# A change to a kernel

A Trainium2 kernel in Tile for eight cores. Each change is traced through the code before it is run; then its result is given, and at the end why.

## The inputs

From the reference program:

~~~python
D_MODEL = 2048
BATCH = 1
SEQ = 512
DEPTH = 1
CHUNK = 64
Q_BLOCK = 2 * CHUNK
POOL_WIDTH = D_MODEL // 2
POOL_WINDOWS = (2, 4, 8, 16)
POOL_GROUPS = len(POOL_WINDOWS)
POOL_GROUP_WIDTH = POOL_WIDTH // POOL_GROUPS
SB_WIDTH = D_MODEL - POOL_WIDTH
SB_HEAD_DIM = 128
SB_HEADS = SB_WIDTH // SB_HEAD_DIM
MIX_WIDTH = POOL_WIDTH + SB_WIDTH
IN_PROJ_WIDTH = POOL_WIDTH + 3 * SB_WIDTH
D_FF = 4 * D_MODEL
DEEPNORM_ALPHA = (2.0 * DEPTH) ** 0.25
DEEPNORM_BETA = (8.0 * DEPTH) ** -0.25
LN_EPS = 1e-5
kernel_name = "hybrid_pool_stickbreaking_deepnorm_block"
_drawn_inputs = setup_float32
def setup_float32(seed: int = 0) -> dict:
    key = jax.random.key(0)
    ks = jax.random.split(key, 16)
    f32 = jnp.float32
    x = jax.random.normal(ks[0], (BATCH, SEQ, D_MODEL), f32)
    ln_in_g = 1.0 + 0.02 * jax.random.normal(ks[1], (D_MODEL,), f32)
    ln_in_b = 0.02 * jax.random.normal(ks[2], (D_MODEL,), f32)
    w_in = jax.random.normal(ks[3], (DEPTH, D_MODEL, IN_PROJ_WIDTH), f32) * D_MODEL ** -0.5
    w_pool = jax.random.normal(ks[4], (DEPTH, POOL_GROUPS, POOL_GROUP_WIDTH, POOL_GROUP_WIDTH), f32) * POOL_GROUP_WIDTH ** -0.5
    pool_scale = 1.0 + 0.02 * jax.random.normal(ks[5], (DEPTH, POOL_GROUPS, POOL_GROUP_WIDTH), f32)
    w_out = jax.random.normal(ks[6], (DEPTH, MIX_WIDTH, D_MODEL), f32) * (MIX_WIDTH ** -0.5 * DEEPNORM_BETA)
    ln1_g = 1.0 + 0.02 * jax.random.normal(ks[7], (DEPTH, D_MODEL), f32)
    ln1_b = 0.02 * jax.random.normal(ks[8], (DEPTH, D_MODEL), f32)
    w_ff1 = jax.random.normal(ks[9], (DEPTH, D_MODEL, D_FF), f32) * D_MODEL ** -0.5
    b_ff1 = 0.02 * jax.random.normal(ks[10], (DEPTH, D_FF), f32)
    w_ff2 = jax.random.normal(ks[11], (DEPTH, D_FF, D_MODEL), f32) * (D_FF ** -0.5 * DEEPNORM_BETA)
    b_ff2 = 0.02 * jax.random.normal(ks[12], (DEPTH, D_MODEL), f32)
    ln2_g = 1.0 + 0.02 * jax.random.normal(ks[13], (DEPTH, D_MODEL), f32)
    ln2_b = 0.02 * jax.random.normal(ks[14], (DEPTH, D_MODEL), f32)
    return {"x": x, "ln_in_g": ln_in_g, "ln_in_b": ln_in_b, "w_in": w_in,
            "w_pool": w_pool, "pool_scale": pool_scale, "w_out": w_out,
            "ln1_g": ln1_g, "ln1_b": ln1_b, "w_ff1": w_ff1, "b_ff1": b_ff1,
            "w_ff2": w_ff2, "b_ff2": b_ff2, "ln2_g": ln2_g, "ln2_b": ln2_b}
def setup_float32(seed=0):
    import zlib
    import numpy as np
    out = dict(_drawn_inputs(seed))
    spreads = {}
    factors = {'pool_scale': 8.0,
     'ln1_g': 2.709,
     'ln1_b': 2.765,
     'b_ff1': 4.694,
     'b_ff2': 18.186,
     'ln2_g': 7.614,
     'ln2_b': 7.713,
     'ln_in_b': 6.111}
    for name, (base, spread) in spreads.items():
        noise = np.random.default_rng([zlib.crc32(name.encode()), seed]).standard_normal(out[name].shape)
        drawn = base * np.exp(spread * noise) if base else spread * noise
        out[name] = __import__('jax').numpy.asarray(drawn.astype(out[name].dtype))
    for name, factor in factors.items():
        out[name] = (out[name] * factor).astype(out[name].dtype)
    return out
def setup_inputs():
    return {k: jnp.asarray(v).astype(jnp.bfloat16) for k, v in setup_float32(0).items()}
~~~

## The kernel

This version passes the check below.

~~~python
import numpy as np
import concourse.bass as bass
import concourse.tile as tile
from concourse import mybir
BF = mybir.dt.bfloat16
F32 = mybir.dt.float32
ACT = mybir.ActivationFunctionType
ALU = mybir.AluOpType
ALPHA = 2.0 ** 0.25
EPS = 1e-5
GROUPS = [list(range(8))]
ALL8 = ("core_a", "core_b", "hbm")
def input_shard_spec():
    return {
        "x": (None, ALL8, None),
        "w_pool": (None, ("core_a", "core_b"), None, None),
        "pool_scale": (None, ("core_a", "core_b"), None),
        "w_out": (None, None, ALL8),
        "w_ff1": (None, None, ALL8),
        "b_ff1": (None, ALL8),
        "w_ff2": (None, None, ALL8),
    }
def _pool_table():
    rc = np.zeros((8, 17), np.float32)
    for c in range(8):
        w = 2 << (c // 2)
        rc[c, 0:16] = w / np.minimum(256 * (c % 2) + np.arange(16) + 1, w)
        rc[c, 16] = 1.0 / w
    return rc
def kernel(tc, ins, outs):
    nc = tc.nc
    PE, V, S, G, SP = nc.tensor, nc.vector, nc.scalar, nc.gpsimd, nc.sync
    out = outs[0]
    rc_d = nc.inline_tensor(_pool_table(), name="tab_rc")
    def dep(inst, on, sync=True):
        tc.add_manual_dep(
            inst.ins, on.ins.name,
            mybir.DependencyInfo(
                mybir.DependencyClass.Sync if sync else mybir.DependencyClass.NoSync,
                mybir.DependencyReason.DATA),
            reason="gate")
    from contextlib import ExitStack
    with ExitStack() as es:
        sb = es.enter_context(tc.tile_pool(name="sb", bufs=1))
        psp = es.enter_context(tc.tile_pool(name="psp", bufs=8, space=bass.MemoryType.PSUM))
        cur = [sb]
        def T(shape, dt, name):
            return cur[0].tile(shape, dt, name=name)
        def P(name, dt=F32):
            n = 512 if dt == F32 else 1024
            return psp.tile([128, n], dt, name=name, tag="ps")
        hT = T([128, 4, 9, 4, 64], BF, "hT")
        HN, PN, AN = 4 * 9 * 4 * 64, 8 * 2 * 256, 8 * 256
        big = T([128, HN + PN + 2 * AN], BF, "big")
        hTm = big[:, 0:HN].rearrange("p (i s f) -> p i s f", i=4, s=9)
        hT = hTm.rearrange("p i s (t k) -> p i s k t", k=4)
        poolT = big[:, HN:HN + PN].rearrange("p (r c t) -> p r c t", r=8, c=2)
        attnT = [big[:, HN + PN + c * AN:HN + PN + (c + 1) * AN].rearrange("p (r t) -> p r t", r=8) for c in range(2)]
        fT0 = T([128, 8, 8, 256], BF, "fT0")
        fall = [fT0[:], big[:, 0:64 * 256].rearrange("p (r j t) -> p r j t", r=8, j=8)]
        RT = [[T([128, 8, 258], BF, f"RT{c}{d}") for d in range(2)] for c in range(2)]
        og = [RT[t // 2][t % 2][:, :, 0:256] for t in range(4)]
        st1 = [T([128, 8, 2, 6], F32, f"st1{c}") for c in range(2)]
        st2 = [T([128, 8, 1 + t // 3, 6], F32, f"st2{t}") for t in range(4)]
        wo = T([128, 16, 256], BF, "wo")
        w1 = T([128, 16, 1024], BF, "w1")
        cb = T([128, 384], BF, "cb")
        prmT = T([128, 74], F32, "prmT")
        ones = T([128, 272], F32, "ones")
        ha = T([128, 2, 512], F32, "ha")
        hg = T([128, 2, 512], F32, "hg")
        epsb = T([128, 1], F32, "epsb")
        prm_g1 = T([128, 2], F32, "prm_g1")
        shared = [big[:], fT0[:]] + [RT[c][d][:] for c in range(2) for d in range(2)]
        shared += [s[:] for s in st1 + st2]
        es.enter_context(tc.manual_schedule())
        cc = es.enter_context(tc.collective(replica_groups=GROUPS, shared_outs=shared, sems=28))
        sems = list(cc.sems)
        def bcast(dst, src, pat, kind="repeat"):
            sem = sems.pop(0)
            inc = cc.remote_dma_broadcast_einops(dst, src, remote_sem=sem, **{kind: pat})
            cc.wait_inc(sem, inc, acquire=[dst])
        def bcast_on(sem, dst, src, pat):
            return cc.remote_dma_broadcast_einops(dst, src, remote_sem=sem, repeat=pat)
        early_cm = tc.tile_pool(name="early", bufs=1)
        early = early_cm.__enter__()
        tmp_cm = tc.tile_pool(name="tmp", bufs=2)
        tmp = tmp_cm.__enter__()
        cur[0] = early
        xs = T([128, 1024], BF, "xs")
        xd = ins["x"][0, :, :]
        wp = T([128, 2, 256], BF, "wp")
        S.preload_act_table_set("natural_log_exp_and_others")
        for p in range(2):
            SP.dma_start(out=xs[:, p * 512:(p + 1) * 512], in_=xd.rearrange("t (h p f) -> p h t f", h=2, p=2)[p])
        prm = T([32, 128], BF, "prm")
        for r0, nm in ((0, "ln_in_g"), (16, "ln_in_b")):
            (SP if r0 == 0 else G).dma_start(out=prm[r0:r0 + 16, :], in_=ins[nm][:].rearrange("(k p) -> k p", p=128))
        SP.dma_start(out=wp[:], in_=ins["w_pool"][0, 0, :, :].rearrange("(c p) n -> p c n", p=128))
        ident, ntri, negm = cb[:, 0:128], cb[:, 128:256], cb[:, 256:384]
        pairm = ha[:, 0, 0:128]
        def select(o, op, base, fill):
            G.affine_select(out=o, in_=o, compare_op=op, fill=fill, base=base, pattern=[[-1, 128]], channel_multiplier=1)
        G.memset(pairm, 0.0)
        for base in (0, 64, -64):
            select(pairm, ALU.not_equal, base, 1.0 / 2048)
        G.memset(ident, 0.0)
        select(ident, ALU.not_equal, 0, 1.0)
        apid = S.partition_id()
        wq = T([128, 16, 128], BF, "wq")
        win = ins["w_in"][0, :, :].rearrange("(k p) n -> p k n", p=128)
        prm2 = T([42, 128], BF, "prm2")
        for k in (0, 8):
            S.dma_start(out=wq[:, k:k + 8, :], in_=win[:, k:k + 8, bass.ds(1024 + apid * 128, 128)])
        warm = T([128, 512], BF, "warm")
        V.memset(warm[:], 0.0)
        nones = T([128, 128], BF, "nones")
        V.memset(nones[:], -1.0)
        V.memset(ones[:], 1.0)
        G.memset(hTm[:, :, 0:1, :], 0.0)
        G.memset(ntri, -1.0)
        select(ntri, ALU.is_ge, 0, 0.0)
        G.memset(negm, -1e30)
        select(negm, ALU.is_ge, 0, 0.0)
        wk = T([128, 16, 128], BF, "wk")
        wv = T([128, 16, 128], BF, "wv")
        wu = T([128, 16, 256], BF, "wu")
        spid = SP.partition_id()
        def load_cols(dst, col, n, parts=2, q=SP):
            st_ = 16 // parts
            return [q.dma_start(out=dst[:, i * st_:(i + 1) * st_, :], in_=win[:, i * st_:(i + 1) * st_, bass.ds(col, n)])
                    for i in range(parts)]
        def load_wu(k0, on=None):
            d = SP.dma_start(out=wu[:, k0:k0 + 4, :], in_=win[:, k0:k0 + 4, bass.ds((spid // 2) * 256, 256)])
            if on is not None:
                dep(d, on)
        load_wu(0)
        load_wu(8)
        for r0, nm in ((0, "ln1_g"), (16, "ln1_b")):
            SP.dma_start(out=prm2[r0:r0 + 16, :], in_=ins[nm][0, :].rearrange("(k p) -> k p", p=128))
        SP.dma_start(out=prm2[32:40, :], in_=ins["b_ff1"][0, :].rearrange("(k p) -> k p", p=128))
        SP.dma_start(out=prm2[40:42, :], in_=ins["pool_scale"][0, 0, :].rearrange("(k p) -> k p", p=128))
        V.memset(epsb[:], EPS)
        def rpow(o, var, e):
            S.activation(o, var, ACT.Ln, bias=epsb[:, 0:1])
            S.activation(o, o, ACT.Exp, scale=e)
        wps = P("warmps")
        def warmup(n):
            for _ in range(n):
                PE.matmul(wps[:], warm[:, 0:128], warm[:], start=True, stop=True)
        mv = T([128, 2, 3], F32, "mv")
        V.memset(mv[:, 0, 2:3], 0.0)
        xn = T([128, 1024], BF, "xn")
        S.activation(xn[:, 0:512], xs[:, 0:512], ACT.Square, accum_out=mv[:, 0, 1:2])
        S.activation(xn[:, 512:896], xs[:, 512:896], ACT.Square, accum_out=mv[:, 1, 1:2])
        xj = wv[:].rearrange("p k n -> p (k n)")
        for p in range(2):
            xp = slice(p * 512, p * 512 + 512)
            V.tensor_scalar(xj[:, xp], xs[:, xp], 1.0, 0.0, ALU.mult, ALU.add, accum_out=mv[:, p, 0:1])
        V.scalar_tensor_tensor(xj[:, 1024:1152], xs[:, 896:1024], 1.0, xs[:, 896:1024], ALU.mult, ALU.mult, accum_out=mv[:, 1, 2:3])
        sps = P("sps")
        for p in range(2):
            PE.matmul(sps[:, 0:3], pairm, mv[:, p, :], start=p == 0, stop=p == 1)
        warmup(1)
        pps = P("pps", BF)
        PE.transpose(pps[:, 0:32], prm[:], ident[0:32, 0:32])
        warmup(2)
        m0 = T([128, 1], F32, "m0")
        r0 = T([128, 1], F32, "r0")
        V.tensor_scalar(m0[:], sps[:, 0:1], sps[:, 0:1], sps[:, 1:2], ALU.mult, ALU.subtract)
        V.tensor_scalar(r0[:], sps[:, 2:3], m0[:, 0:1], 0.0, ALU.subtract, ALU.max)
        V.tensor_copy(m0[:], sps[:, 0:1])
        rpow(r0[:], r0[:], -0.5)
        for p0, p1 in ((0, 256), (256, 1024)):
            V.tensor_scalar(xn[:, p0:p1], xs[:, p0:p1], m0[:, 0:1], r0[:, 0:1], ALU.subtract, ALU.mult)
        V.tensor_copy(prmT[:, 0:32], pps[:, 0:32])
        hsend = [T([128, 64, 4], BF, f"hsend{i}") for i in range(4)]
        for i in range(4):
            for b in range(2):
                tp = P(f"tp{i}{b}", BF)
                PE.transpose(tp[:, 0:128], xn[:, (2 * i + b) * 128:(2 * i + b + 1) * 128], ident)
                for h in range(2):
                    k = 8 * h + 2 * i + b
                    dst, src = hsend[i][:, :, 2 * h + b], tp[:, h * 64:h * 64 + 64]
                    if b == 0:
                        V.tensor_scalar(dst, src, prmT[:, k:k + 1], prmT[:, 16 + k:17 + k], ALU.mult, ALU.add)
                    else:
                        hs = S.activation(dst, src, ACT.Identity, bias=prmT[:, 16 + k:17 + k], scale=prmT[:, k:k + 1])
            bcast(hTm[:, i, 1:9, :], hsend[i][:].rearrange("p t k -> p (t k)"), "R p f -> S p R f")
            if i == 0:
                warmup(1)
            if i == 2:
                load_wu(4, hs)
        warmup(5)
        load_wu(12, hs)
        load_cols(wk, 2048 + spid * 128, 128)
        rct = T([128, 17], F32, "rct")
        SP.dma_start(out=rct[:], in_=rc_d[bass.ds(spid, 1), :].to_broadcast([128, 17]))
        load_cols(wv, 3072 + spid * 128, 128)
        SP.dma_start(out=wo[:], in_=ins["w_out"][0, :, :].rearrange("(k p) n -> p k n", p=128))
        w1v = ins["w_ff1"][0, :, :].rearrange("(k p) n -> p k n", p=128)
        def load_w1(q, on=None, ks=range(2)):
            for k in ks:
                d = SP.dma_start(out=w1[:, 8 * k:8 * k + 8, q * 256:(q + 1) * 256],
                                 in_=w1v[:, 8 * k:8 * k + 8, q * 256:(q + 1) * 256])
                if on is not None:
                    dep(d, on)
        def each_k():
            n_ = 0
            for i in range(4):
                for h in range(2):
                    for b in range(2):
                        yield n_, 8 * h + 2 * i + b, i, 2 * h + b
                        n_ += 1
        def proj(ps, w, ns=range(16), by_k=True):
            for n_, (_, k, i, kk) in enumerate(sorted(each_k(), key=lambda e: e[by_k])):
                if n_ in ns:
                    PE.matmul(ps[:], w[:, k, :], hT[:, i, 1:9, kk, :], start=n_ == 0, stop=n_ == 15)
        qps = P("qps")
        ups = [P("ups0"), P("ups1")]
        vpid = V.partition_id()
        hf4 = (vpid & 1) * 4
        hW = T([128, 4, 4, 272], BF, "hW")
        qT = T([128, 512], BF, "qT")
        kT = T([128, 512], BF, "kT")
        def gather_h(i):
            V.tensor_copy(hW[:, i, :, 0:16], hT[:, i, bass.ds(hf4, 1), :, 48:64].rearrange("p r k t -> p (r k) t"))
            V.tensor_copy(hW[:, i, :, 16:272].rearrange("p k (r t) -> p k r t", r=4),
                          hT[:, i, bass.ds(hf4 + 1, 4), :, :].rearrange("p r k t -> p k r t"))
        def proj_u(i):
            for n_, k, i_, kk in each_k():
                for c in range(2):
                    if i_ == i:
                        PE.matmul(ups[c][:, 0:272], wu[:, k, c * 128:(c + 1) * 128], hW[:, i, kk, :], start=n_ == 0,
                                  stop=n_ == 15)
        for i in range(4):
            proj(qps, wq, range(4 * i, 4 * i + 4), by_k=False)
            gather_h(i)
            if i < 2:
                proj_u(i)
        S.mul(qT[:], qps[:], 128.0 ** -0.5)
        for i in (2, 3):
            proj_u(i)
        pps2 = P("pps2", BF)
        PE.transpose(pps2[:, 0:42], prm2[:], ident[0:42, 0:42])
        V.tensor_copy(prmT[:, 32:74], pps2[:, 0:42])
        cs = T([128, 2, 272], F32, "cs")
        dif = T([128, 2, 256], F32, "dif")
        dfT = T([128, 2, 256], BF, "dfT")
        woff = nc.s_assert_within(16 - (2 << (vpid // 2)), 0, 14, skip_runtime_bounds_check_because="partition_id is 0..7")
        for c in range(2):
            V.tensor_tensor_scan(cs[:, c, :], ones[:], ups[c][:, 0:272], 0.0, ALU.mult, ALU.add)
        V.tensor_tensor(dif[:], cs[:, :, 16:272], cs[:, :, bass.ds(woff, 256)], ALU.subtract)
        V.tensor_tensor(dif[:, :, 0:16], dif[:, :, 0:16], rct[:, 0:16].unsqueeze(1).to_broadcast([128, 2, 16]), ALU.mult)
        for c in range(2):
            V.scalar_tensor_tensor(dfT[:, c, :], dif[:, c, :], rct[:, 16:17], ups[c][:, 16:272], ALU.mult, ALU.subtract)
        kps = P("kps")
        proj(kps, wk)
        S.copy(kT[:], kps[:])
        yps = P("yps")
        for c2 in range(2):
            for c in range(2):
                PE.matmul(yps[:, c2 * 256:(c2 + 1) * 256], wp[:, c, c2 * 128:(c2 + 1) * 128], dfT[:, c, :],
                          start=c == 0, stop=c == 1)
        yp = T([128, 2, 256], BF, "yp")
        for c2 in range(2):
            ypi = V.tensor_scalar(yp[:, c2, :], yps[:, c2 * 256:(c2 + 1) * 256], prmT[:, 72 + c2:73 + c2], None, ALU.mult)
        bcast(poolT, yp[:], "R p c t -> S p R c t")
        load_w1(0, ypi)
        load_w1(1, ypi, range(1))
        vps = P("vps")
        def proj_v(tb):
            for n_, (_, k, i, kk) in enumerate(sorted(each_k(), key=lambda e: e[1])):
                PE.matmul(vps[:, tb * 128:(tb + 1) * 128], hT[:, i, 1 + 2 * tb:3 + 2 * tb, kk, :], wv[:, k, :],
                          start=n_ == 0, stop=n_ == 15)
        proj_v(0)
        W = [512, 384, 256, 128]
        zps, sp, na = [P(f"z{kb}") for kb in range(4)], [None] * 4, [None] * 4
        for kb in (3, 2, 1, 0):
            PE.matmul(zps[kb][:, 0:W[kb]], kT[:, kb * 128:(kb + 1) * 128], qT[:, kb * 128:512], start=True, stop=False)
            PE.matmul(zps[kb][:, 0:128], ident, negm, start=False, stop=True)
        for tb in range(1, 4):
            proj_v(tb)
        nas = [dif[:].rearrange("p a b -> p (a b)"), cs[:].rearrange("p a b -> p (a b)")[:, 0:384]]
        for kb in (3, 2, 1, 0):
            na[kb] = nas[kb] if kb < 2 else T([128, W[kb]], F32, f"na{kb}")[:]
            sp[kb] = warm if kb == 0 else T([128, W[kb]], BF, f"sp{kb}")
            V.tensor_scalar(na[kb], zps[kb][:, 0:W[kb]], 20.0, None, ALU.min)
        for kb in (3, 2):
            S.activation(na[kb], na[kb], ACT.Exp)
        for kb in (3, 2, 1, 0):
            S.activation(na[kb], na[kb], ACT.Ln, bias=1.0)
            V.tensor_tensor(sp[kb][:], zps[kb][:, 0:W[kb]], na[kb], ALU.max)
            if kb >= 2:
                S.activation(na[kb - 2], na[kb - 2], ACT.Exp)
        vv = T([128, 4, 128], BF, "vv")
        V.tensor_copy(vv[:].rearrange("p a b -> p (a b)"), vps[:])
        rps = {}
        def wo_pool(c, d):
            rp = P(f"rp{c}{d}")
            rps[c, d] = rp
            n_ = 0
            for g in range(4):
                for ct in range(2):
                    PE.matmul(rp[:, 0:256], wo[:, 2 * g + ct, d * 128:(d + 1) * 128], poolT[:, 2 * g + c, ct, :],
                              start=n_ == 0, stop=False)
                    n_ += 1
        aT = [None] * 4
        for kb in range(3, -1, -1):
            for k2 in range(kb + 1, 4):
                o = (k2 - kb) * 128
                PE.matmul(zps[kb][:, o:W[kb]], nones[:], sp[k2][:], start=False, stop=False, skip_group_check=True)
            PE.matmul(zps[kb][:, 0:W[kb]], ntri, sp[kb][:], start=False, stop=True, skip_group_check=True)
            aT[kb] = T([128, W[kb]], BF, f"aT{kb}")
            S.activation(aT[kb][:], zps[kb][:, 0:W[kb]], ACT.Exp)
        wo_pool(0, 0)
        at = [T([128, 256], BF, f"at{c}") for c in range(2)]
        gate = None
        for c in range(2):
            ops_ = P(f"ops{c}")
            kbs = range(2 * c + 2)
            for kb in kbs:
                q0 = max(256 * c, 128 * kb)
                PE.matmul(ops_[:, q0 - 256 * c:256], vv[:, kb, :], aT[kb][:, q0 - 128 * kb:256 * (c + 1) - 128 * kb],
                          start=kb == 0, stop=kb == kbs[-1])
            gate = V.tensor_copy(at[c][:], ops_[:, 0:256])
            bcast(attnT[c], at[c][:], "R p t -> S p R t")
        V.tensor_copy(prm_g1[:], prmT[:, bass.ds(32 + vpid * 2, 2)])
        hown = hT[:, bass.ds(vpid & 3, 1), 1:9, bass.ds((vpid // 4) * 2, 2), :].rearrange("p i r k t -> p k (i r) t")
        V.tensor_scalar(ha[:].rearrange("p d (r t) -> p d r t", r=8), hown, ALPHA, None, ALU.mult)
        for d in range(2):
            V.tensor_scalar(hg[:, d, :], ha[:, d, :], prm_g1[:, d:d + 1], None, ALU.mult)
        for d in range(2):
            V.tensor_copy(RT[0][d][:, :, 256], prmT[:, 32:48].rearrange("p (r d) -> p d r", d=2)[:, d, :])
            V.tensor_copy(RT[0][d][:, :, 257], prmT[:, 48:64].rearrange("p (r d) -> p d r", d=2)[:, d, :])
        for cd in ((0, 1), (1, 0), (1, 1)):
            wo_pool(*cd)
        tmp_cm.__exit__(None, None, None)
        early_cm.__exit__(None, None, None)
        late = es.enter_context(tc.tile_pool(name="late", bufs=1, reuse_waits="tile"))
        tmp = es.enter_context(tc.tile_pool(name="tmp2", bufs=2, reuse_waits="tile"))
        cur[0] = late
        w2 = T([128, 64, 256], BF, "w2")
        w2v = ins["w_ff2"][0, :, :].rearrange("(k p) n -> p k n", p=128)
        def load_w2(i, on):
            dep(SP.dma_start(out=w2[:, 8 * i:8 * i + 8, :], in_=w2v[:, 8 * i:8 * i + 8, :]), on)
        ro = T([128, 2, 512], BF, "ro")
        rps_ = [T([128, 2, 256], BF, f"rp{c}") for c in range(2)]
        rrow = T([128, 4, 256], BF, "rrow")
        gates = []
        def wo_attn(c, d):
            rp = rps[c, d]
            for r in range(8):
                PE.matmul(rp[:, 0:256], wo[:, 8 + r, d * 128:(d + 1) * 128], attnT[c][:, r, :], start=False, stop=r == 7)
            cs_ = slice(c * 256, (c + 1) * 256)
            gates.append(V.scalar_tensor_tensor(rps_[c][:, d, :], rp[:, 0:256], prm_g1[:, d:d + 1], hg[:, d, cs_],
                                                ALU.mult, ALU.add))
            bcast(RT[c][d][:, :, 0:256], rps_[c][:, d, :], "R p t -> S p R t")
            V.tensor_tensor(ro[:, d, cs_], rp[:, 0:256], ha[:, d, cs_], ALU.add)
        def row_major(c):
            s6 = T([128, 2, 6], F32, f"s6{c}")
            for t in range(2):
                tr = P(f"tr{2 * c + t}", BF)
                for d in range(2):
                    o = (2 * c + t) * 128
                    PE.transpose(tr[:, d * 128:(d + 1) * 128], ro[:, d, o:o + 128], ident)
                S.copy(rrow[:, 2 * c + t, :], tr[:, 0:256])
                last = V.bn_stats(out=s6[:, t, :], in_=tr[:, 0:256])
            bcast(st1[c][:], s6[:], "R p t f -> S p R t f")
            return last
        wo_attn(0, 0)
        wo_attn(0, 1)
        load_w1(1, gates[1], range(1, 2))
        wo_attn(1, 0)
        row_major(0)
        wo_attn(1, 1)
        load_w1(2, gates[3])
        load_w1(3, gates[3])
        rows = T([128, 5, 256], BF, "rows")
        for i, nm in enumerate(("ln1_g", "ln1_b", "b_ff2", "ln2_g", "ln2_b")):
            src = ins[nm][:, bass.ds(spid * 256, 256)].to_broadcast([128, 256])
            SP.dma_start(out=rows[:, i, :], in_=src)
        mean_bc, std_bc = [None] * 2, [None] * 2
        m1 = T([128, 4], F32, "m1")
        r1 = T([128, 4], F32, "r1")
        r1sq = T([128, 4], F32, "r1sq")
        lnv = T([128, 4], F32, "lnv")
        hl = [T([128, 2, 2, 2], BF, f"hl{c}") for c in range(2)]
        def stats_col(c):
            ag = T([128, 2, 2], F32, f"ag{c}")
            for t in range(2):
                V.bn_aggr(out=ag[:, t, :], in_=st1[c][:, :, t, :])
            ms = T([128, 2, 2], F32, f"ms{c}")
            S.activation(lnv[:, 2 * c:2 * c + 2], ag[:, :, 1], ACT.Ln, bias=epsb[:, 0:1])
            S.activation(ms[:, 1, :], lnv[:, 2 * c:2 * c + 2], ACT.Exp, scale=0.5)
            V.tensor_copy(m1[:, 2 * c:2 * c + 2], ag[:, :, 0])
            V.tensor_copy(ms[:, 0, :], ag[:, :, 0])
            V.tensor_copy(hl[c][:, 0], ms[:])
            V.tensor_tensor(hl[c][:, 1], ms[:], hl[c][:, 0], ALU.subtract)
        def stats_row(c):
            bp = P(f"bcp{c}")
            for w in range(2):
                for t in range(2):
                    for hi in range(2):
                        PE.matmul(bp[:, (2 * w + t) * 128:(2 * w + t + 1) * 128],
                                  hl[c][:, hi, w, t:t + 1].to_broadcast([128, 128]), ident, start=hi == 0, stop=hi == 1)
            b_ = T([128, 512], F32, f"bc{c}")
            S.copy(b_[:], bp[:])
            mean_bc[c], std_bc[c] = b_[:, 0:256], b_[:, 256:512]
        def ff1_mm(c, j):
            nn = 258 if c == 0 else 256
            fp = P(f"fp{c}{j}")
            for d in range(2):
                for r in range(8):
                    PE.matmul(fp[:, 0:nn], w1[:, 2 * r + d, j * 128:(j + 1) * 128], RT[c][d][:, r, 0:nn],
                              start=(d, r) == (0, 0), stop=(d, r) == (1, 7))
            return fp
        GB = T([128, 8, 2], F32, "GB")
        fs = wo[:].rearrange("p (c j) t -> p c j t", c=2)
        fsem = [sems.pop(0) for _ in range(2)]
        def ff1_act(c, j, fp):
            if c == 0:
                V.tensor_scalar(GB[:, j, 0:1], fp[:, 256:257], -1.0, None, ALU.mult)
                V.tensor_tensor(GB[:, j, 1:2], fp[:, 257:258], prmT[:, 64 + j:65 + j], ALU.add)
            t1 = tmp.tile([128, 256], F32, name="t1")
            V.scalar_tensor_tensor(t1[:], mean_bc[c], GB[:, j, 0:1], fp[:, 0:256], ALU.mult, ALU.add)
            V.scalar_tensor_tensor(t1[:], std_bc[c], GB[:, j, 1:2], t1[:], ALU.mult, ALU.add)
            i = V.scalar_tensor_tensor(fs[:, c, j, :], t1[:], 0.0, t1[:], ALU.max, ALU.mult)
            inc = bcast_on(fsem[c], fall[c][:, :, j, :], fs[:, c, j, :], "R p t -> S p R t")
            if j == 7:
                cc.wait_inc(fsem[c], 8 * inc, acquire=[fall[c]])
            return i
        fps = []
        for j in range(8):
            fps.append(ff1_mm(0, j))
            if j == 0:
                last = row_major(1)
                load_w2(0, last)
                load_w2(1, last)
            if j == 1:
                stats_col(0)
            if j == 2:
                stats_row(0)
                ff1_act(0, 0, fps[0])
                ff1_act(0, 1, fps[1])
            if j >= 2:
                last = ff1_act(0, j, fps[j])
            if 3 <= j < 7:
                load_w2(j - 1, last)
            if j == 3:
                stats_col(1)
            if j == 6:
                stats_row(1)
        for j in range(8):
            last = ff1_act(1, j, ff1_mm(1, j))
            if 1 <= j < 3:
                load_w2(j + 5, last)
        res = ha[:].rearrange("p d (t f) -> p (d t) f", f=256)
        cr = T([128, 2, 256], F32, "cr")
        S.activation(r1[:], lnv[:], ACT.Exp, scale=-0.5)
        S.activation(r1sq[:], lnv[:], ACT.Exp, scale=-1.0)
        v1 = T([128, 1], F32, "v1")
        eps2 = T([128, 1], F32, "eps2")
        S.activation(v1[:], lnv[:, 3:4], ACT.Exp)
        V.tensor_scalar(eps2[:], v1[:], v1[:, 0:1], EPS, ALU.mult, ALU.mult)
        zero = T([128, 128], BF, "zero")
        V.memset(zero[:], 0.0)
        V.tensor_scalar(cr[:, 0, :], rows[:, 0, :], ALPHA, None, ALU.mult)
        V.scalar_tensor_tensor(cr[:, 1, :], rows[:, 1, :], ALPHA, rows[:, 2, :], ALU.mult, ALU.add)
        for t in range(4):
            V.scalar_tensor_tensor(res[:, t, :], rrow[:, t, :], m1[:, t:t + 1], cr[:, 0, :], ALU.subtract, ALU.mult)
            V.scalar_tensor_tensor(res[:, t, :], res[:, t, :], r1[:, t:t + 1], cr[:, 1, :], ALU.mult, ALU.add)
        outv = out[0, :, :].rearrange("(n p) (r f) -> n p r f", n=4, r=8)
        last_ps = []
        def ff2_mm(ps, t, c0, c1, first=True):
            for r in range(8):
                for j in range(8):
                    PE.matmul(ps, fall[t // 2][:, r, j, (t % 2) * 128:(t % 2 + 1) * 128], w2[:, 8 * r + j, c0:c1],
                              start=first and (r, j) == (0, 0), stop=(r, j) == (7, 7), skip_group_check=not first)
        def gather(t, yo, cuts=(0, 128)):
            for h, (p0, p1) in enumerate(zip(cuts, cuts[1:])):
                bcast(og[t][p0:p1], yo[p0:p1, :], "R p f -> S p R f")
                (S if h % 2 else SP).dma_start(out=outv[t, p0:p1], in_=og[t][p0:p1])
        for t in range(3):
            yps_ = P(f"y2{t}")
            ff2_mm(yps_[:, 0:256], t, 0, 256)
            y = T([128, 256], F32, f"y{t}")
            s6 = T([128, 1, 6], F32, f"ls{t}")
            V.scalar_tensor_tensor(y[:], yps_[:, 0:256], r1sq[:, t:t + 1], res[:, t, :], ALU.mult, ALU.add)
            V.bn_stats(out=s6[:, 0, :], in_=y[:])
            bcast(st2[t][:], s6[:], "R p h f -> S p R h f")
            if t == 1:
                for h in range(2):
                    lp = P(f"lp{h}")
                    PE.matmul(lp[:, 0:128], zero[:], zero[:], start=True, stop=True)
                    V.tensor_scalar(lp[:, 0:128], res[:, 3, h * 128:(h + 1) * 128], v1[:, 0:1], None, ALU.mult)
                    last_ps.append(lp)
            mv2 = T([128, 2], F32, f"mv2{t}")
            V.bn_aggr(out=mv2[:], in_=st2[t][:].rearrange("p r h f -> p (r h f)"))
            rpow(mv2[:, 1:2], mv2[:, 1:2], -0.5)
            V.scalar_tensor_tensor(y[:], y[:], mv2[:, 0:1], rows[:, 3, :], ALU.subtract, ALU.mult)
            yo = T([128, 256], BF, f"yo{t}")
            V.scalar_tensor_tensor(yo[:], y[:], mv2[:, 1:2], rows[:, 4, :], ALU.mult, ALU.add)
            gather(t, yo)
        y = T([128, 256], F32, "y3")
        s6 = T([128, 2, 6], F32, "ls3")
        for h, lp in enumerate(last_ps):
            ff2_mm(lp[:, 0:128], 3, h * 128, (h + 1) * 128, first=False)
            V.bn_stats(out=s6[:, h, :], in_=lp[:, 0:128])
        bcast(st2[3][:], s6[:], "R p h f -> S p R h f")
        mv2 = T([128, 2], F32, "mv23")
        V.bn_aggr(out=mv2[:], in_=st2[3][:].rearrange("p r h f -> p (r h f)"))
        S.activation(mv2[:, 1:2], mv2[:, 1:2], ACT.Ln, bias=eps2[:, 0:1])
        S.activation(mv2[:, 1:2], mv2[:, 1:2], ACT.Exp, scale=-0.5)
        for h, lp in enumerate(last_ps):
            c = slice(h * 128, (h + 1) * 128)
            V.scalar_tensor_tensor(y[:, c], lp[:, 0:128], mv2[:, 0:1], rows[:, 3, c], ALU.subtract, ALU.mult)
        yo = T([128, 256], BF, "yo3")
        V.scalar_tensor_tensor(yo[:], y[:], mv2[:, 1:2], rows[:, 4, :], ALU.mult, ALU.add)
        gather(3, yo, (0, 48, 96, 128))
~~~

## The check

Each version is built for the chip and then run in the instruction-level simulator with its race detector on. The run must end, and the outputs must be finite and agree with the reference within bounds. A version can fail by a data race, a semaphore race, a deadlock, NaN or inf, wrong values, a read of memory that it has not written, or a refusal by the build. The simulator fills memory that was never written with NaN and refuses most reads of bytes that still belong to an earlier tile. Tile gives a tile its slot at its first write; tiles of one tag take their slots in the order in which the code first writes them, while other ready work may be reordered; a deadlock over slots is found when the kernel is built. The race detector takes semaphore waits and drains, with what follows from them, as order. Queue order serves between TensorE's matmuls and transposes, except in the row-tile case below; on another engine it does not order a compute instruction's write after an earlier compute instruction's read, whatever the distance. It also counts as data races, when nothing orders them, two engines on one PSUM bank and 32-partition quadrant, reads included; two matmuls from different row tiles of one tiling mode into one bank and quadrant; and two Pool instructions in which different Q7 cores both read or both write the same 16 partitions, the cores being counted from each operand's start partition. A wait on an engine's compute instruction covers its earlier compute instructions. Most reads of SBUF or PSUM bytes last written under another tensor's name are refused, padding included.

## Change 1, to the kernel above

~~~diff
--- before.py
+++ after.py
@@ -64,7 +64,7 @@
         st2 = [T([128, 8, 1 + t // 3, 6], F32, f"st2{t}") for t in range(4)]
         wo = T([128, 16, 256], BF, "wo")
         w1 = T([128, 16, 1024], BF, "w1")
-        cb = T([128, 384], BF, "cb")
+        cb = T([128, 256], BF, "cb")
         prmT = T([128, 74], F32, "prmT")
         ones = T([128, 272], F32, "ones")
         ha = T([128, 2, 512], F32, "ha")
@@ -97,7 +97,7 @@
         for r0, nm in ((0, "ln_in_g"), (16, "ln_in_b")):
             (SP if r0 == 0 else G).dma_start(out=prm[r0:r0 + 16, :], in_=ins[nm][:].rearrange("(k p) -> k p", p=128))
         SP.dma_start(out=wp[:], in_=ins["w_pool"][0, 0, :, :].rearrange("(c p) n -> p c n", p=128))
-        ident, ntri, negm = cb[:, 0:128], cb[:, 128:256], cb[:, 256:384]
+        ident, ntri = cb[:, 0:128], cb[:, 128:256]
         pairm = ha[:, 0, 0:128]
         def select(o, op, base, fill):
             G.affine_select(out=o, in_=o, compare_op=op, fill=fill, base=base, pattern=[[-1, 128]], channel_multiplier=1)
@@ -120,8 +120,6 @@
         G.memset(hTm[:, :, 0:1, :], 0.0)
         G.memset(ntri, -1.0)
         select(ntri, ALU.is_ge, 0, 0.0)
-        G.memset(negm, -1e30)
-        select(negm, ALU.is_ge, 0, 0.0)
         wk = T([128, 16, 128], BF, "wk")
         wv = T([128, 16, 128], BF, "wv")
         wu = T([128, 16, 256], BF, "wu")
@@ -216,6 +214,9 @@
             for n_, (_, k, i, kk) in enumerate(sorted(each_k(), key=lambda e: e[by_k])):
                 if n_ in ns:
                     PE.matmul(ps[:], w[:, k, :], hT[:, i, 1:9, kk, :], start=n_ == 0, stop=n_ == 15)
+        pps2 = P("pps2", BF)
+        PE.transpose(pps2[:, 0:42], prm2[:], ident[0:42, 0:42])
+        V.tensor_copy(prmT[:, 32:74], pps2[:, 0:42])
         qps = P("qps")
         ups = [P("ups0"), P("ups1")]
         vpid = V.partition_id()
@@ -241,9 +242,6 @@
         S.mul(qT[:], qps[:], 128.0 ** -0.5)
         for i in (2, 3):
             proj_u(i)
-        pps2 = P("pps2", BF)
-        PE.transpose(pps2[:, 0:42], prm2[:], ident[0:42, 0:42])
-        V.tensor_copy(prmT[:, 32:74], pps2[:, 0:42])
         cs = T([128, 2, 272], F32, "cs")
         dif = T([128, 2, 256], F32, "dif")
         dfT = T([128, 2, 256], BF, "dfT")
@@ -277,10 +275,12 @@
         W = [512, 384, 256, 128]
         zps, sp, na = [P(f"z{kb}") for kb in range(4)], [None] * 4, [None] * 4
         for kb in (3, 2, 1, 0):
-            PE.matmul(zps[kb][:, 0:W[kb]], kT[:, kb * 128:(kb + 1) * 128], qT[:, kb * 128:512], start=True, stop=False)
-            PE.matmul(zps[kb][:, 0:128], ident, negm, start=False, stop=True)
+            PE.matmul(zps[kb][:, 0:W[kb]], kT[:, kb * 128:(kb + 1) * 128], qT[:, kb * 128:512], start=True, stop=True)
         for tb in range(1, 4):
             proj_v(tb)
+        def causal(a):
+            G.affine_select(out=a[:, 0:128], in_=a[:, 0:128], compare_op=ALU.is_lt, fill=0.0, base=0,
+                            pattern=[[-1, 128]], channel_multiplier=1)
         nas = [dif[:].rearrange("p a b -> p (a b)"), cs[:].rearrange("p a b -> p (a b)")[:, 0:384]]
         for kb in (3, 2, 1, 0):
             na[kb] = nas[kb] if kb < 2 else T([128, W[kb]], F32, f"na{kb}")[:]
@@ -291,6 +291,7 @@
         for kb in (3, 2, 1, 0):
             S.activation(na[kb], na[kb], ACT.Ln, bias=1.0)
             V.tensor_tensor(sp[kb][:], zps[kb][:, 0:W[kb]], na[kb], ALU.max)
+            causal(sp[kb])
             if kb >= 2:
                 S.activation(na[kb - 2], na[kb - 2], ACT.Exp)
         vv = T([128, 4, 128], BF, "vv")
@@ -313,17 +314,18 @@
             PE.matmul(zps[kb][:, 0:W[kb]], ntri, sp[kb][:], start=False, stop=True, skip_group_check=True)
             aT[kb] = T([128, W[kb]], BF, f"aT{kb}")
             S.activation(aT[kb][:], zps[kb][:, 0:W[kb]], ACT.Exp)
+            causal(aT[kb])
         wo_pool(0, 0)
         at = [T([128, 256], BF, f"at{c}") for c in range(2)]
-        gate = None
-        for c in range(2):
-            ops_ = P(f"ops{c}")
+        opss = [P("ops0"), P("ops1")]
+        for c in (1, 0):
             kbs = range(2 * c + 2)
             for kb in kbs:
                 q0 = max(256 * c, 128 * kb)
-                PE.matmul(ops_[:, q0 - 256 * c:256], vv[:, kb, :], aT[kb][:, q0 - 128 * kb:256 * (c + 1) - 128 * kb],
+                PE.matmul(opss[c][:, q0 - 256 * c:256], vv[:, kb, :], aT[kb][:, q0 - 128 * kb:256 * (c + 1) - 128 * kb],
                           start=kb == 0, stop=kb == kbs[-1])
-            gate = V.tensor_copy(at[c][:], ops_[:, 0:256])
+        for c in range(2):
+            V.tensor_copy(at[c][:], opss[c][:, 0:256])
             bcast(attnT[c], at[c][:], "R p t -> S p R t")
         V.tensor_copy(prm_g1[:], prmT[:, bass.ds(32 + vpid * 2, 2)])
         hown = hT[:, bass.ds(vpid & 3, 1), 1:9, bass.ds((vpid // 4) * 2, 2), :].rearrange("p i r k t -> p k (i r) t")
@@ -396,14 +398,14 @@
             V.tensor_copy(m1[:, 2 * c:2 * c + 2], ag[:, :, 0])
             V.tensor_copy(ms[:, 0, :], ag[:, :, 0])
             V.tensor_copy(hl[c][:, 0], ms[:])
-            V.tensor_tensor(hl[c][:, 1], ms[:], hl[c][:, 0], ALU.subtract)
+            V.tensor_tensor(hl[c][:, 1, 0], ms[:, 0], hl[c][:, 0, 0], ALU.subtract)
         def stats_row(c):
             bp = P(f"bcp{c}")
             for w in range(2):
                 for t in range(2):
-                    for hi in range(2):
+                    for hi in range(2 - w):
                         PE.matmul(bp[:, (2 * w + t) * 128:(2 * w + t + 1) * 128],
-                                  hl[c][:, hi, w, t:t + 1].to_broadcast([128, 128]), ident, start=hi == 0, stop=hi == 1)
+                                  hl[c][:, hi, w, t:t + 1].to_broadcast([128, 128]), ident, start=hi == 0, stop=hi == 1 - w)
             b_ = T([128, 512], F32, f"bc{c}")
             S.copy(b_[:], bp[:])
             mean_bc[c], std_bc[c] = b_[:, 0:256], b_[:, 256:512]
~~~

### Trace

1. The hunks, in order.
- `cb` shrinks from 384 to 256 bf16 columns, and `negm` loses its view, its memset and its select on Pool.
- The `pps2` tile, its transpose and `V.tensor_copy(prmT[:, 32:74], ...)` move ahead of `qps`.
- The score matmuls lose the `ident, negm` partner and now carry `start=True, stop=True`. `causal` is defined.
- `causal(sp[kb])` follows the max, and `causal(aT[kb])` follows the final Exp.
- `opss` holds both output tiles. Its matmuls run for c=1, then c=0, and the copies and broadcasts stay in order 0, 1. `gate` goes.
- `hl[c][:, 1]` is written only at w=0, and `stats_row` runs `range(2 - w)` with `stop=hi == 1 - w`.

2. `cb` and `negm`. The remaining views are `cb[:, 0:128]` and `cb[:, 128:256]`, exactly 256 columns. The only consumer of `negm` was the removed matmul. The Pool memset of `hTm[:, :, 0:1, :]` and both writes of `ntri` remain. SBUF use drops by 256 bytes per partition.

3. Does the moved transpose read anything unwritten? `prm2` has rows 0:16, 16:32, 32:40 and 40:42 loaded by SP DMAs issued well before. All 42 rows are written, and `ident[0:42, 0:42]` exists. The copy fills `prmT[:, 32:74]`, and its readers (`prmT[:, 72 + c2...]`, `prm_g1`, RT columns, `GB`) all come later. The transpose waits for DMAs, for Pool's writes of `ident` and for a PSUM slot freed by readers of an earlier tile, and these wait on none of the projections, so no cycle arises.

4. PSUM slots. First writes run tp00 to tp31, `pps2`, `qps`, `ups0`, `ups1`, `kps`, `yps`, `vps`, z3, z2, z1, z0, rp00, `ops1`, `ops0`, then the other three `rp`. At `ups1` the live set is `pps2`, `qps`, `ups0` and `ups1`, plus tps that have readers already queued. At z0 it is `vps` and four z tiles, with `yps` already read by the `yp` scaling. At rp00 it is at most z0 to z3, `vps` and rp00, six tiles. With `ops1` and `ops0` it would be eight even if no z were released, yet all z readers precede them in code. The attention phase therefore fits the eight banks. Afterwards rp01, rp10 and rp11 can take z slots, whose last readers are the four Exps that depend on nothing later. The `opss` list creates ops0 before ops1, but a slot is given at first write, so the reversed first writes bind nothing.

5. Mask polarity. The old `negm` kept -1e30 where p - j >= 0, with p the key and j the query, so valid entries were p < j. `causal` has base 0, multiplier 1, pattern -1 and `is_lt`: it keeps p - j < 0 and fills 0.0 elsewhere. For p=0, j=0: 0 < 0 is false, filled. For p=0, j=1: kept. For p=127, j=127: filled. The valid sets agree.

6. Does `sp` hold the old values? Formerly a masked z gave min = about -1e30, Exp = 0, Ln(1) = 0, max = 0. Now the unmasked z gives a finite softplus, and `causal` overwrites it with 0. The suffix sums through `nones` and `ntri` see the same zeros. The `W[kb]` layout puts the diagonal block of every kb at columns 0:128, since the moving operand starts at `qT[:, kb * 128:...]`, so `a[:, 0:128]` is the right slice for all four.

7. Can a masked Exp overflow before the fill? For columns 0:128 of `zps[kb]`, the `nones` matmuls start at o = 128 or more, so only `ntri` subtracts there. A masked key p >= j has no valid later key, leaving z itself. Here q and k come from a normalised h through weights scaled by D_MODEL**-0.5, and q carries 128**-0.5, so z has spread near 1. `ln_in_b` at 6.111 * 0.02 adds about 0.12 per element. Exp of such z is far from the fp32 limit of about 88 in the exponent. A finite number is then replaced by 0.

8. Accumulation bits. The score matmul starts over all of `W[kb]` and sets bits there. Later matmuls with `start=False` land in the same columns and add. The Trainium skill's PSUM page states that `last_mm` has no effect beyond 0x0, so ending the first group early does not change the sum. VectorE reads of zps between them are a different engine on the same bank; they are tracked as accesses to the same tile, and the new form removes a PE write rather than adding one.

9. Are the Pool selects legal and ordered? `sp[kb]` and `aT[kb]` are SBUF bf16 tiles, `sp[0]` being `warm`, [128, 512]. Pool never touches PSUM here. In-place bf16 selects already occur on `ntri`. The chain for `sp` is V write, Pool read-write, PE read; for `aT` it is S write, Pool read-write, PE read. Every link is on declared tiles and crosses engines, so it receives a semaphore. All selects start at partition 0 and span 128, so Q7 core k touches the same 16 partitions in each, and no pair crosses cores. `is_lt` is a compare op not used elsewhere in the code with `affine_select`; the Trainium skill does not say which compares the instruction takes, so this remains a residual risk rather than a finding.

10. Output matmuls. For c=1: kb=0 has q0=256 and reads `aT[0][:, 256:512]` into 0:256 with start; kb=1 reads `aT[1][:, 128:384]`; kb=2 reads `aT[2][:, 0:256]`; kb=3 has q0=384 and reads `aT[3][:, 0:128]` into 128:256. For c=0: kb=0 reads `aT[0][:, 0:256]`, kb=1 reads `aT[1][:, 0:128]` into 128:256. Each first matmul covers 256 columns, so nothing is unwritten. The tiles are different banks, so neither start clears the other.

11. Broadcast order. `bcast(attnT[0])` still pops its semaphore before `attnT[1]`, identically on all cores. Could Pool selects queued before it block a peer? They depend on V and S work of the same core. The earlier `poolT` send precedes its own wait everywhere, so no cross-core cycle forms. Later remote writes into `big` for `fall[1]` need every peer's RT sends, which follow that peer's `attnT` reads; Pool does not read `big` in the new code.

12. Removed `gate`: the later list is `gates`, filled in `wo_attn`. No printed line reads `gate`.

13. Statistics. `hl[c][:, 1, 0]`, `ms[:, 0]` and `hl[c][:, 0, 0]` are all [128, 2]. For w=0: hi=0 start, hi=1 stop. For w=1: only hi=0, with start True and stop True. The unwritten `hl[c][:, 1, 1]` is therefore never read. Each start in `bp` clears bits, but earlier groups are complete and keep their data.

14. What does bf16 std cost? Relative error is at most about 2**-9. It multiplies `GB[:, j, 1]`, a bias of order 0.1, against hidden values of order 1, giving a few 1e-4, below the bf16 rounding of `fs` itself. The mean keeps both halves. `r1`, `r1sq` and `eps2` come from fp32 `lnv`, untouched.

15. Weighing. No race, cycle, unwritten read or space fault was found. The riskiest new access is the in-place Pool write of `aT[kb]` between the ScalarE Exp and the TensorE reads. It closes through `causal(aT[kb])` operating on the same tile slice that `aT[kb][:, q0 - 128 * kb:...]` later reads. Exactly the old zeros arrive there. What remains is acceptance of `is_lt` by the select instruction. The forecast is that the version passes.

Verdict before the run: it passes the check (chance of passing: 85 in 100).

### Result

The version was refused by the build.

~~~text
AssertionError: affine_select: compare_op=is_lt must be one of is_gt, is_ge, is_equal, not_equal, the comparisons TENSOR_SCALAR_AFFINE_SELECT encodes (neuron-cc: NCC_IXCG808 "Unimplemented ALU opcode"); for < / <= negate base, channel_multiplier and the pattern steps and use is_gt / is_ge
~~~

## Trying a fix

The build refuses `compare_op=is_lt` in `affine_select` and lists `is_gt`, `is_ge`, `is_equal` and `not_equal` as the only comparisons it takes. The change set this off with the helper `causal`, whose call passes `compare_op=ALU.is_lt`, `base=0`, `pattern=[[-1, 128]]` and `channel_multiplier=1`. It keeps an element where p - j < 0, with p the partition (key) and j the column (query). Both `causal(sp[kb])` and `causal(aT[kb])` go through this call, so it is the one place to mend. A repair must keep the same set p < j with an accepted comparison. Negating both sides gives j - p > 0: `is_gt`, pattern step 1, multiplier -1, and base 0 unchanged. The `select` helper is called only with `not_equal` and `is_ge`, so it needs nothing.

~~~diff
--- before.py
+++ after.py
@@ -280,6 +280,6 @@
             proj_v(tb)
         def causal(a):
-            G.affine_select(out=a[:, 0:128], in_=a[:, 0:128], compare_op=ALU.is_lt, fill=0.0, base=0,
-                            pattern=[[-1, 128]], channel_multiplier=1)
+            G.affine_select(out=a[:, 0:128], in_=a[:, 0:128], compare_op=ALU.is_gt, fill=0.0, base=0,
+                            pattern=[[1, 128]], channel_multiplier=-1)
         nas = [dif[:].rearrange("p a b -> p (a b)"), cs[:].rearrange("p a b -> p (a b)")[:, 0:384]]
         for kb in (3, 2, 1, 0):
~~~

The listed comparison `is_gt` closes the refusal. With j - p > 0 the diagonal is filled with 0.0 and p=0, j=1 is kept, so the mask is the intended one. The patch adds no tile, instruction or wait. The remaining risk lies in what the refusal hid: the moved `pps2` slot, the reversed output groups, the Pool writes between ScalarE and TensorE, and the bf16 std. None shows a fault in the code, so a pass is likely. Chance of passing: 88 in 100.

The patched version passed the check.

The run confirms that the build accepts the negated select and that the whole patched version passes; it was not run on a chip. The patch cures the fault for the check: both `causal` calls keep the mask that the change intended. It adds no order, and gives up no overlap and no part of the change. No hunk, such as the moved `pps2` or the bf16 std, was tested alone.

## Why change 1 failed

The rule comes from the instruction's encoding: a comparison that it cannot encode stops the build where the instruction is made. The definition of `causal` raises nothing, so the assertion stops at its first call, for kb=3. Before the change the mask came from `negm`, built like `ntri` through `select(..., ALU.is_ge, 0, ...)`, an encodable form.

On a chip. The build refuses this version, so no program exists and nothing reaches a chip.

The trace in hindsight. Step 9 had the right operand in view and weighed it too lightly. It noted that `is_lt` is "a compare op not used elsewhere in the code with `affine_select`" and closed this as "a residual risk rather than a finding". Step 15 then forecast a pass over that open point.

The printed code gave a sign but no list of legal compares: every other select uses `not_equal` or `is_ge`, and the triangular masks `ntri` and `negm` are both made with `is_ge`. The list itself appears only in the message, so the sign could not settle the case, but it deserved more weight than a chance of 85 leaves it.

Step 14 also slipped, without bearing on the result. Rounding to bf16, with its 8 significant bits, has a relative error of up to about 2**-8, not 2**-9; against a bias of order 0.1 that is still a few 1e-4. Step 5's mask polarity was right, and the patched version keeps that same mask.

To carry over. When a change gives `affine_select` a compare that the kernel's other selects do not use, check it against is_gt, is_ge, is_equal and not_equal, and turn a "less than" mask round by negating base, `channel_multiplier` and pattern steps and using `is_gt` (`is_ge` for "at most").
